# A change to a kernel

A Trainium2 kernel in raw Bass. Each change is traced through the code before it is run; then its result is given, and at the end why.

## The inputs

From the reference program:

~~~python
D_MODEL = 1024
BATCH = 1
SEQ = 256
DEPTH = 1
MEM_LEN = 256
SSM_WIDTH = 512
SSM_GROUP = 16
SSM_GROUPS = SSM_WIDTH // SSM_GROUP
SSM_STATE = 64
DSA_HEADS = 8
DSA_HEAD_DIM = 64
IDX_HEADS = 4
IDX_DIM = 64
IDX_TOPK_MAX = 256
Q_BLOCK = 128
MEM_HEADS = 4
MEM_HEAD_DIM = 128
N_BRANCHES = 3
ROPE_THETA = 10000.0
N_GROUPS = 4
EXPERTS_PER_GROUP = 8
N_EXPERTS = N_GROUPS * EXPERTS_PER_GROUP
TOP_K_EXPERTS = 2
EXPERT_FF = 512
EPS = 1e-6
IN_SPLITS = (SSM_WIDTH, DSA_HEADS * DSA_HEAD_DIM, DSA_HEAD_DIM, DSA_HEAD_DIM, IDX_HEADS * IDX_DIM, IDX_DIM, IDX_HEADS, MEM_HEADS * MEM_HEAD_DIM, N_BRANCHES * D_MODEL)
IN_COLS = sum(IN_SPLITS)
F32 = jnp.float32
DEPTH_2 = 2
SWA_HEADS = 8
SWA_KV_HEADS = 2
SWA_HEAD_DIM = 64
SWA_WINDOW = 128
SWA_BLOCK = 128
GLA_HEADS = 4
GLA_DK = D_MODEL // 2 // GLA_HEADS
GLA_DV = D_MODEL // GLA_HEADS
GLA_GATE_RANK = 16
GLA_TAU = 16.0
GLA_CHUNK = 64
D_FF = 2816
SWA_Q_W = SWA_HEADS * SWA_HEAD_DIM
SWA_KV_W = SWA_KV_HEADS * SWA_HEAD_DIM
def setup_inputs(seed=0):
    out = dict(first_inputs(seed))
    for name, value in second_inputs(seed + 1).items():
        if name != "x":
            out[name + "_2"] = value
    return out
def setup_inputs(seed=0):
    import zlib
    import numpy as np
    out = dict(_drawn_inputs(seed))
    spreads = {}
    factors = {'g_mem': 2.828,
     'lam_re': 8.0,
     'g_q': 3.005,
     'g_k': 4.494,
     'g_qm': 4.674,
     'g_km': 3.171,
     'b_group': 3.103,
     'b_expert': 3.42,
     'ffn1_norm_2': 4.233,
     'mix_norm_2': 3.057,
     'swa_q_norm_2': 8.0,
     'swa_k_norm_2': 8.0,
     'swa_sinks_2': 4.661,
     'gla_gate_bias_2': 2.988,
     'gla_out_norm_2': 6.419,
     'ffn2_norm_2': 5.13}
    for name, (base, spread) in spreads.items():
        noise = np.random.default_rng([zlib.crc32(name.encode()), seed]).standard_normal(out[name].shape)
        drawn = base * np.exp(spread * noise) if base else spread * noise
        out[name] = __import__('jax').numpy.asarray(drawn.astype(out[name].dtype))
    for name, factor in factors.items():
        out[name] = (out[name] * factor).astype(out[name].dtype)
    return out
~~~

## The kernel

This version passes the check below. Parts that the changes do not touch are left out, as marked.

~~~python
from contextlib import ExitStack
import numpy as np
import concourse.bass as bass
from concourse import mybir
F32 = mybir.dt.float32
F32R = mybir.dt.float32r
BF16 = mybir.dt.bfloat16
I32 = mybir.dt.int32
ALU = mybir.AluOpType
ACT = mybir.ActivationFunctionType
AX = mybir.AxisListType.X
P = 128
D = 1024
KB = D // P
SEQ = 256
NT = SEQ // P
# ... lines 17 to 23 left out
EXPERTS = 32
GROUPS = 4
EXPERT_FF = 512
SLOTS = 64
EXTRA_TILES = (2 * SEQ) // (SLOTS + 1)
TILES = EXPERTS + EXTRA_TILES
TRIP_TILES = 8
TRIPS = EXPERTS // TRIP_TILES
GROUP_TILES = 4
# ... lines 33 to 79 left out
    def next(self):
        self.n += 1
        return self.value()
# ... lines 83 to 93 left out
def plan():
    units, shape, tiles, split = Order(), {}, Order(), Order()
    marks = {s: Order() for s in SIGNALS}
    banks, fills, bank_of = [Order() for _ in range(8)], [], {}
# ... lines 98 to 100 left out
    def fill(name, b):
        banks[b].event(name)
        bank_of[name] = b
        fills.append(name)
# ... lines 105 to 130 left out
        for b, (_, hh, t) in zip(into, parts):
# ... lines 132 to 171 left out
    def small(name):
        fill(name, small_bank[0] % 4)
        small_bank[0] += 1
# ... lines 175 to 200 left out
    for t in range(2):
        small(("mqT", t)); small(("mkT", t))
    small_probs("dsa", 1, 4)
    small_scores("mem", 0, 2)
    small_scores("mem", 1, 2)
    small(("dsa", "O", 1))
    small_probs("mem", 0, 2)
# ... lines 208 to 213 stand in the diff
            unit(("up", br, c), 4, 512)
            for t in range(2):
                fill(("up", br, c, t), 4 + 2 * c + t)
    turn("m", (0, 1, 2, 3), rows=True, gained=False, stats=False)
    for c in range(2):
        panel(("wo", c))
        for t in range(2):
            fill(("wo", c, t), 4 + 2 * c + t)
    mark("residual", *(("wo", c, t) for c in range(2) for t in range(2)))
    mark("gained", *(("f", hh, t) for hh in range(2) for t in range(2)))
# ... lines 224 to 234 stand in the diff
    def glu_loop(tag, loop, trips, tail):
# ... lines 236 to 279 left out
        for half in range(2):
# ... lines 281 to 283 left out
    def tile_period(k, up, gate, pick, gathers):
# ... lines 285 to 300 left out
        if up:
# ... lines 302 to 304 left out
        mark("out_hi", (k, 0), (k, 1)); mark("out_split", (k, 0), (k, 1)); mark("scattered", k)
# ... lines 306 to 312 stand in the diff
    mark("gathered_act", *(("first", 0, kb) for kb in range(1, KB, 2)))
    expert_unit(("g", "first")); expert_unit(("u", "first")); expert_unit(("g", "second"))
    fill(("g", "first"), 0); fill(("u", "first"), 1)
    for kb in range(2):
        fill(("G", "first", 1, kb), 2 + kb)
        mark("gathered_act", ("first", 1, kb))
# ... lines 319 to 414 left out
def bass_hybrid_moe_then_swa_gla(nc, A, out):
    units, unit_shape, banks, bank_of, marks, tiles, split = plan()
    unit_names = list(units.at)
    PRE_UNITS = unit_names.index((("wo", 1), 1)) + 1
    with ExitStack() as ctx:
        def sbuf(name, shape, dt=F32):
            return ctx.enter_context(nc.sbuf_tensor(name, shape, dt))
        def semaphore(name):
            return ctx.enter_context(nc.semaphore(name))
# ... lines 424 to 435 left out
        at_yl, y_lo = placed("y_lo", [P, 3, 4, SEQ], F32R)
# ... lines 437 to 441 left out
        x_sb = sbuf("x_sb", [P, NT, D])
        xn = sbuf("xn", [P, NT, D])
# ... lines 444 to 449 left out
        ps = ctx.enter_context(nc.psum_tensor("ps", [P, 8, 512], F32))
# ... lines 451 to 462 left out
        w_route = const(KB * 36).rearrange("p (k n) -> p k n", n=36)
# ... lines 464 to 466 left out
        eps = const(1)
# ... lines 468 to 470 left out
        r_of = {n: const(2) for n in ("mem", "x", "f", "n1", "n2", "n3")}
        comb4 = const(16).rearrange("p (h c) -> p h c", c=4)
        hs = const(40)
# ... lines 474 to 539 left out
        R_OFF = W_SIZE - 2 * UNIT - 8192
        W_r = view_at("W_r", [P, 8192 + 2 * UNIT], at_W + 4 * R_OFF, F32R)
        h_full = area(R_OFF, KB, SEQ)
        junk_f = area(R_OFF + 2048, D)
# ... lines 544 to 557 left out
        h_rows = [b[:, :, :].rearrange("p k s -> p (k s)").rearrange("p (t d) -> p t d", t=2) for b in (a_hi, a_lo)]
        low_g, low_u, sil_e, hid_e = (xn[:, i // 2, 512 * (i % 2):512 * (i % 2) + 512] for i in range(4))
        o = 1664
        before = area(o, P); o += P
# ... lines 562 to 567 left out
        gain_row = area(o, D); o += D
        rt = area(o, 2, 36); o += 72
# ... lines 570 to 586 left out
        slot_weight = area(o, TILES); o += TILES
        place_rows = area(o, 2, SEQ); o += 2 * SEQ
# ... lines 589 to 622 left out
        done = {s: semaphore(s) for s in SIGNALS}
        bank_filled = [semaphore(f"bank_filled{b}") for b in range(8)]
        bank_freed = [semaphore(f"bank_freed{b}") for b in range(8)]
# ... lines 626 to 633 left out
        expert_hi = semaphore("expert_hi")
        expert_lo = semaphore("expert_lo")
# ... lines 636 to 649 left out
        vector_step = semaphore("vector_step")
# ... lines 651 to 657 left out
            def nth(self, signal, event):
                return marks[signal].number(event, self.regs) + 1
            def fills(self, name):
                return banks[bank_of[name]].number(name, self.regs) + 1
            def psum(self, name):
                return ps[:, bank_of[name], :]
# ... lines 664 to 691 left out
            def expert_raw(self, name):
                return moe_raw[tiles.at[name][0] % MOE_RAW]
            def expert_hi(self, name):
                return moe_hi[{"u": 0, "g": 2}[name[0][0]] + name[1]]
            def split_number(self, name):
                return split.number(name, self.regs)
# ... lines 698 to 865 left out
        def _(pe):
            E = Engine(counts_steps=True)
            nth, regs, step = E.nth, E.regs, E.step
            def bank(name):
                b = bank_of[name]
                if banks[b].at[name][0] > 0:
                    pe.wait_ge(bank_freed[b], banks[b].number(name, regs))
                return ps[:, b, :]
            def fill(ins, name):
                ins.then_inc(bank_filled[bank_of[name]], 1)
# ... lines 876 to 915 left out
            def rows_panel(names, fills, lhs=(a_hi, a_lo), fresh=None, meanwhile=None, between=None):
                dst, k0 = [bank(f) for f in fills], 0
                for i, name in enumerate(names):
                    rows_unit(name, fills, dst, lhs, k0, i == 0, i == len(names) - 1, fresh,
                              meanwhile if i == 0 else None)
                    k0 += unit_shape[name][0]
                    if between and i == 0:
                        between()
# ... lines 924 to 1017 left out
            def halves(n):
                return [(n, 0), (n, 1)]
# ... lines 1020 to 1028 left out
            def turn_rows(tag, src=xn):
                for hh in range(2):
                    for t in range(2):
                        pe.wait_ge(done["rows"], nth("rows", (tag, hh, t)))
                        turn_part(tag, hh, t, src)
            def turn_half(tag, hh, signal, event, src=x_sb):
                for t in range(2):
                    pe.wait_ge(done[signal], nth(signal, (event, hh, t)))
                    turn_part(tag, hh, t, src)
            def turn_residual(tag, event):
                for hh in range(2):
                    for t in range(2):
                        pe.wait_ge(done["residual"], nth("residual", (event, hh, t)))
                        turn_part(tag, hh, t, x_sb)
# ... lines 1043 to 1123 left out
            def up(br, c):
                pe.wait_ge(done["branch"], nth("branch", br if br == "ssm" else (br, 1)))
                raw_rows([("up", br, c)], [("up", br, c, t) for t in range(2)], y_full[:, ("ssm", "dsa", "mem").index(br)])
# ... lines 1127 to 1168 left out
            up("ssm", 0)
            dsa_attended(1)
            mem_probs(0)
            up("ssm", 1)
            mem_attended(0)
            mem_probs(1)
# ... lines 1175 to 1192 stand in the diff
                    turn_blocks((*k, "hT", t), [src[:, t, j * P:j * P + P] for j in range(nb)])
            def down(k, acc, nb):
# ... lines 1195 to 1224 left out
            def glu_finish(tag, acc, src, w, following):
# ... lines 1226 to 1237 left out
                down_unit(z, 0, end, acc, closing=[(tag, "acc", 0, t) for t in range(2)])
# ... lines 1239 to 1251 stand in the diff
                kw = dict(skip_group_check=True)
# ... lines 1253 to 1256 left out
                fill(pe.matmul(dst[:, 64:96], ones, member[:, 1], start=False, stop=True, **kw), "ranks")
            def gather(name, kb, releases=False):
                dst = bank(name)
                for half in range(2):
                    for t in range(2):
                        if releases and half == 0 and t == 1:
                            m.then_inc(expert_used, 1)
                        m = pe.matmul(dst[:, half * SEQ:half * SEQ + SEQ], h_rows[half][:, t, kb * P:kb * P + P], pick[:, t, :],
                                      start=half == 0 and t == 0, stop=half == 1 and t == 1, skip_group_check=True)
                fill(m, name)
            def expert_rows(name, group, q, releases=False):
                dst = bank(name)
                for half in range(2):
                    pe.wait_ge(expert_lo, E.split_number((name, half)) + 1)
                    hi, lo = E.expert_hi((name, half)), E.expert_raw((name, half))[1]
                    for k in range(4):
                        a = packed_rows[group][:, 4 * half + k, q, :]
                        m = pe.matmul(dst, a, hi[:, k * 512:k * 512 + 512], start=half == 0 and k == 0, stop=False,
                                      skip_group_check=True)
                        if releases and half == 0 and k == 0:
                            m.then_inc(expert_used, 1)
                        m = pe.matmul(dst, a, lo[:, k * 512:k * 512 + 512], start=False, stop=half == 1 and k == 3,
                                      skip_group_check=True)
                    if half == 0:
                        m.then_inc(expert_used, 1)
                fill(m, name)
# ... lines 1283 to 1298 left out
            def period(k, acc):
                which, q = k
                up, gate = which == "loop" or q < EXTRA_TILES - 1, which == "loop" or q < EXTRA_TILES - 2
# ... lines 1302 to 1308 left out
                kb = 2 * ((q + 1) % GROUP_TILES)
# ... lines 1310 to 1324 left out
                for c in range(2):
                    pe.wait_ge(done["out_split"], nth("out_split", (k, c)))
                    for t in range(2):
                        m = pe.matmul(acc[t][c], spread[:, t * P:t * P + P], out_parts[:, c, :], start=False, stop=False,
                                      skip_group_check=True)
# ... lines 1330 to 1332 left out
            def final_period(acc):
# ... lines 1334 to 1340 left out
                def part(c, half):
# ... lines 1342 to 1348 left out
                def scatter(c):
                    pe.wait_ge(done["out_split"], nth("out_split", (k, c)))
                    for t in range(2):
                        m = pe.matmul(acc[t][c], spread[:, t * P:t * P + P], out_parts[:, c, :], start=False, stop=False,
                                      skip_group_check=True)
# ... lines 1354 to 1365 left out
            def zeroed_sums(tag, releases=None):
                acc = [[bank((tag, "acc", c, t)) for c in range(2)] for t in range(2)]
                for t in range(2):
                    for c in range(2):
                        for q in range(4):
                            m = pe.matmul(acc[t][c][:, q * P:q * P + P], zero_b[:, :], zero_b[:, :], start=q == 0,
                                          stop=False, skip_group_check=True)
                            if releases is not None and t == c == q == 0:
                                m.then_inc(releases, 1)
                return acc
            def experts():
                route()
                pe.wait_ge(done["places"], nth("places", 0))
                dst = bank("token_rows")
# ... lines 1380 to 1383 left out
                fill(m, "token_rows")
                pe.wait_ge(done["row_lo"], nth("row_lo", 1))
# ... lines 1386 to 1391 stand in the diff
                    for t in range(2):
# ... lines 1393 to 1405 stand in the diff
                with pe.Fori(0, TRIPS) as i:
# ... lines 1407 to 1434 left out
            for l in range(LAYERS):
# ... lines 1436 to 1554 left out
                for c in range(2):
                    rows_panel(halves(("pb", c)), [("pb", c, t) for t in range(2)], fresh="o",
                               between=(lambda: turn_half("m2", 0, "rows", "m2", rb)) if c == 1 else None)
                for c in range(2):
                    rows_panel(halves(("wo2", c)), [("wo2", c, t) for t in range(2)], fresh="m2",
                               meanwhile=(lambda: turn_half("m2", 1, "rows", "m2", rb)) if c == 0 else None,
                               between=(lambda: turn_half("n3", 0, "residual", "wo2")) if c == 1 else None)
# ... lines 1562 to 1565 left out
        def _(act):
# ... lines 1567 to 1578 left out
            def hi(name, ahead=0):
# ... lines 1580 to 1582 left out
                act.activation(E.hi_view(name, ahead), E.raw_view(name, ahead), ACT.Copy).then_inc(hi_split, 1)
            def hi1(name):
# ... lines 1585 to 1588 left out
                act.activation(E.pre_halves(name)[0], E.pre_view(name), ACT.Copy).then_inc(pre_hi, 1)
            def copy_out(name, signal_event, dst, src=None, func=ACT.Copy, scale=1.0, signal="evacuated"):
# ... lines 1591 to 1594 left out
                act.activation(dst, p_, func, scale=scale).then_inc(bank_freed[bank_of[name]], 1)
                act.wait_ge(bank_freed[bank_of[name]], fills(name))
                if signal_event is not None:
                    act.sem_inc(done[signal], 1)
            def inverse_root(event, sums, r, n):
                act.activation(r, sums, ACT.Ln, scale=1.0 / n, bias=eps).then_inc(scalar_step, 1)
# ... lines 1601 to 1606 stand in the diff
                    act.wait_ge(scalar_step, step.next())
                inverse_root(tag, st_ss, r_of[tag], D)
            def turned_hi(tag, full=None, to=a_hi, parts=range(2)):
                for hh in parts:
                    for t in range(2):
                        at = (slice(None), slice(4 * hh, 4 * hh + 4), slice(t * P, t * P + P))
                        if full is not None:
                            act.wait_ge(done["gained"], nth("gained", (tag, hh, t)))
# ... lines 1615 to 1619 left out
                        act.activation(to[at], src, ACT.Copy).then_inc(done["turned_hi"], 1)
# ... lines 1621 to 1623 left out
            act.activation(par[:, 3], par[:, 0], ACT.Exp).then_inc(done["ssm_act"], 1)
# ... lines 1625 to 1653 left out
            for i, (n, dst, w) in enumerate((("km", km_sb, 512), ("vm", vm_sb, 512), ("kvi", kvi, 452), ("q", q_sb, 512),
# ... lines 1655 to 1657 left out
                for t in range(2):
                    copy_out((n, t), (n, t), dst[:, t, 0:w], lambda p_: p_[:, 0:w],
                             scale=r_of["mem" if n in ("km", "vm") else "x"][:, t:t + 1])
# ... lines 1661 to 1718 left out
            def exponentials(tag, t, pr, at, n):
                act.wait_ge(done["maxed"], nth("maxed", (tag, t)))
                for h in range(n):
                    ins = act.activation(pr[:, h, :], pr[:, h, :], ACT.Exp, bias=mx[:, at + h:at + h + 1],
                                         accum_out=rs[:, at + h:at + h + 1])
# ... lines 1724 to 1762 left out
            def expert_rounded(name, half, ahead=0, back=6):
                u = (name, half)
                n0 = tiles.at[u][0]
                if n0 == 2:
                    act.wait_ge(unit_used, E.unit_value((("gate", 5), 1)) + 1)
                elif n0 < 4:
                    act.wait_ge(unit_used, PRE_UNITS - 2 + {0: 0, 1: 1, 3: 2}[n0])
                else:
# ... lines 1771 to 1782 stand in the diff
                        act.wait_ge(done["hidden"], nth("hidden", (*prior, t)))
                    act.wait_ge(bank_filled[bank_of[(*k, "g", t)]], fills((*k, "g", t)))
                    p_ = psum((*k, "g", t))[:, 0:w]
                    act.activation(dst[:, t, 0:w], p_, ACT.Silu, scale=r[:, t:t + 1]).then_inc(bank_freed[bank_of[(*k, "g", t)]], 1)
                    act.wait_ge(bank_freed[bank_of[(*k, "g", t)]], fills((*k, "g", t)))
                    act.sem_inc(done["silu"], 1)
            def route():
                act.wait_ge(done["route_in"], nth("route_in", 0))
                act.activation(rts(0, 4), rts(0, 4), ACT.Exp).then_inc(done["route"], 1)
                act.wait_ge(done["route"], nth("route", "exp"))
                act.wait_ge(done["route_in"], nth("route_in", 1))
                act.activation(rts(5, 1), rts(5, 1), ACT.Exp).then_inc(done["route"], 1)
                act.wait_ge(done["route"], nth("route", "expert"))
            def lower_half(event, b, count, dst):
                act.wait_ge(bank_filled[b], count)
                act.activation(dst[0:SLOTS], ps[SLOTS:P, b, :], ACT.Copy).then_inc(done["lower"], 1)
# ... lines 1799 to 1814 left out
                act.sem_inc(done["gathered_act"], 1)
            def period(k):
                which, q = k
                up, gate = ("u", k) in period_units(k), ("g", k) in period_units(k)
                gathers = which == "loop" or q < GROUP_TILES - 1
                kb, group = 2 * ((q + 1) % GROUP_TILES), ((q + 1) // GROUP_TILES + 1) % 2
# ... lines 1821 to 1833 left out
                if up:
                    gated(k)
                for name, ahead in following:
                    expert_rounded(name, 0, ahead)
                    expert_rounded(name, 1, ahead)
                act.wait_ge(done["scattered"], marks["scattered"].number(k, regs))
                output_rounded(k, 0)
# ... lines 1841 to 1852 stand in the diff
                lower_half(("first", "u"), bank_of[("u", "first")], fills(("u", "first")), low_u)
                for kb in range(2):
                    gathered_copy(("G", "first", 1, kb), kb, 1)
                gated("first")
                expert_rounded(("g", "second"), 1, back=4)
                regs["moe"] = 0
                expert_rounded(("u", ("loop", 0)), 0, back=4)
# ... lines 1860 to 1866 left out
                for k in periods("tail"):
                    if k == final_tile:
                        act.wait_ge(expert_used, 6 * TILES - 2)
# ... lines 1870 to 1878 left out
            def glu(tag, dst, tail, r):
# ... lines 1880 to 1896 left out
                for t in range(2):
# ... lines 1898 to 1900 left out
                    ins = act.activation(dst[:, t, 0:tail], psum((*K, "g", 0))[:, t * tail:t * tail + tail], ACT.Silu,
                                         scale=r[:, t:t + 1])
# ... lines 1903 to 1913 left out
            for l in range(LAYERS):
# ... lines 1915 to 1951 left out
                for i in range(2):
                    act.wait_ge(bank_filled[bank_of[("lgT", i)]], fills(("lgT", i)))
                    p_ = psum(("lgT", i))
                    for j in range(2):
                        ins = act.activation(gb_[:, 2 * i + j, :], p_[:, j * SEQ:j * SEQ + SEQ], ACT.Identity,
                                             bias=gate_bias[:, l, 2 * i + j:2 * i + j + 1])
# ... lines 1958 to 2079 left out
        def _(dve):
# ... lines 2081 to 2111 left out
                            dve.sem_inc(done["gained"], 1)
# ... lines 2113 to 2449 left out
            attended("mem", 0, 2)
            lo1((("wo", 0), 0))
            weighted_up(1, 0)
# ... lines 2453 to 2458 stand in the diff
            turned("m")
            lo1((("wo", 1), 1))
            dve.wait_ge(tables_loaded, 16)
            ts(tile_at, iota[:, 0:TILES], float(SLOTS), None, ALU.mult).then_inc(vector_step, 1)
            dve.wait_ge(vector_step, step.next())
            ts(group_at, iota[:, 0:TILE_GROUPS], float(SLOTS * GROUP_TILES), None, ALU.mult).then_inc(vector_step, 1)
# ... lines 2465 to 2471 left out
            ts(p_high, p_col, SLOTS - 0.5, None, ALU.is_ge).then_inc(vector_step, 1)
            dve.wait_ge(vector_step, step.next())
            stt(out=p_base, in0=p_high, scalar=-float(SLOTS), in1=p_col, op0=ALU.mult, op1=ALU.add).then_inc(vector_step, 1)
# ... lines 2475 to 2477 left out
            def residual(tag_of, event, scale=None, parts=range(2)):
                for c in parts:
                    for t in range(2):
                        name = tag_of(c, t)
                        dve.wait_ge(bank_filled[bank_of[name]], fills(name))
                        p_, dst = psum(name), x_sb[:, t, c * 512:c * 512 + 512]
                        if scale is None:
                            tt(dst, dst, p_, ALU.add).then_inc(bank_freed[bank_of[name]], 1)
                            dve.wait_ge(bank_freed[bank_of[name]], fills(name))
                        else:
# ... lines 2488 to 2495 stand in the diff
                    tt(h_full[:, 4 * hh:4 * hh + 4, t * P:t * P + P], psum(name).rearrange("p (k s) -> p k s", s=P),
                       gain["f"][:, 4 * hh:4 * hh + 4].unsqueeze(2).broadcast_to([P, 4, P]), ALU.mult)\
# ... lines 2498 to 2523 stand in the diff
                    p_ = psum((*k, "u", t))[:, 0:w]
                    dve.wait_ge(done["silu"], marks["hidden"].number((*k, t), regs) + 1)
                    ins = stt(out=dst[:, t, 0:w], in0=p_, scalar=weight(t), in1=gate_[:, t, 0:w], op0=ALU.mult, op1=ALU.mult)
                    ins.then_inc(bank_freed[bank_of[(*k, "u", t)]], 1)
                    dve.wait_ge(bank_freed[bank_of[(*k, "u", t)]], fills((*k, "u", t)))
                    dve.sem_inc(done["hidden"], 1)
            def hidden_turned(k, nb):
                for t in range(2):
# ... lines 2532 to 2536 left out
                    dve.sem_inc(done["hidden_turned"], 1)
            def hidden_end(k, dst, gate_, w, weight):
# ... lines 2539 to 2548 left out
                dve.sem_inc(done["hidden"], 1)
            def hidden_end_turned(k, nb):
# ... lines 2551 to 2554 left out
                split_out(p_, hi_, lo_).then_inc(bank_freed[b], 1)
# ... lines 2556 to 2561 stand in the diff
                        op1=ALU.add).then_inc(bank_freed[bank_of[("rt", t)]], 1)
                    dve.wait_ge(bank_freed[bank_of[("rt", t)]], fills(("rt", t)))
                bc = lambda v, n: v.broadcast_to([P, 2, n])
                G, Lx = rt[:, :, 0:4], rt[:, :, 4:36]
                dve.tensor_reduce(rts(1, 1), G, AX, ALU.max).then_inc(vector_step, 1)
                dve.wait_ge(vector_step, step.next())
                tt(rts(0, 4), G, bc(rts(1, 1), 4), ALU.subtract).then_inc(done["route_in"], 1)
                dve.wait_ge(done["route_in"], nth("route_in", 0))
                tt(rts(2, 4), G, bc(rts(1, 1), 4), ALU.is_equal).then_inc(vector_step, 1)
# ... lines 2571 to 2595 left out
                stt(out=rts(3, 32), in0=rts(8, 32), scalar=2 * NEG, in1=rts(3, 32), op0=ALU.mult, op1=ALU.add).then_inc(vector_step, 1)
                dve.wait_ge(vector_step, step.next())
                best(rts(3, 32), rts(5, 1), rts(9, 32))
                tt(member, rts(8, 32), rts(9, 32), ALU.add).then_inc(done["masks"], 1)
# ... lines 2600 to 2605 stand in the diff
                dve.wait_ge(done["route"], nth("route", "expert"))
                ts(rts(7, 1), rts(5, 1), 1.0, None, ALU.add).then_inc(vector_step, 1)
                dve.wait_ge(vector_step, step.next())
                tt(rts(6, 1), rts(6, 1), rts(7, 1), ALU.mult).then_inc(vector_step, 1)
                dve.wait_ge(vector_step, step.next())
                dve.reciprocal(rts(6, 1), rts(6, 1)).then_inc(vector_step, 1)
# ... lines 2612 to 2621 stand in the diff
                name = "ranks"
                dve.wait_ge(bank_filled[bank_of[name]], fills(name))
# ... lines 2624 to 2628 left out
                ts(extra, n, SLOTS + 0.5, None, ALU.is_ge).then_inc(vector_step, 1)
                dve.wait_ge(vector_step, step.next())
                for c in (2, 3):
                    stt(out=extra, in0=n, scalar=c * SLOTS + 0.5, in1=extra, op0=ALU.is_ge, op1=ALU.add).then_inc(vector_step, 1)
# ... lines 2633 to 2636 left out
                tt(shift, upto, extra, ALU.subtract).then_inc(vector_step, 1)
# ... lines 2638 to 2662 left out
            def picked(event, group):
                for t in range(2):
                    a, b = (p_group[:, 2 * t + j, group] for j in range(2))
                    ts(pick[:, t], iota, a, None, ALU.is_equal).then_inc(vector_step, 1)
                    dve.wait_ge(vector_step, step.next())
                    ins = stt(out=pick[:, t], in0=iota, scalar=b, in1=pick[:, t].bitcast(F32), op0=ALU.is_equal, op1=ALU.add)
                    if t == 0:
                        ins.then_inc(vector_step, 1)
                        dve.wait_ge(vector_step, step.next())
                ins.then_inc(done["picked"], 1)
                dve.wait_ge(done["picked"], nth("picked", event))
            def spots():
                for j in range(2):
                    tt(prod, rank[:, 0:2], rts(8 + j, 32), ALU.mult).then_inc(vector_step, 1)
                    dve.wait_ge(vector_step, step.next())
                    dve.tensor_reduce(p_rank[:, :, j:j + 1], prod, AX, ALU.add).then_inc(vector_step, 1)
                    dve.wait_ge(vector_step, step.next())
                ts(p_chunk, p_rank, SLOTS - 0.5, None, ALU.is_ge).then_inc(vector_step, 1)
                dve.wait_ge(vector_step, step.next())
                for c in (2, 3):
                    stt(out=p_chunk, in0=p_rank, scalar=c * SLOTS - 0.5, in1=p_chunk, op0=ALU.is_ge, op1=ALU.add)\
                        .then_inc(vector_step, 1)
                    dve.wait_ge(vector_step, step.next())
                stt(out=p_slot, in0=p_chunk, scalar=-float(SLOTS), in1=p_rank, op0=ALU.mult, op1=ALU.add).then_inc(vector_step, 1)
                dve.wait_ge(vector_step, step.next())
                tt(p_tile, p_place, p_slot, ALU.subtract).then_inc(vector_step, 1)
                dve.wait_ge(vector_step, step.next())
                four = lambda v, n: v.rearrange("p t j -> p (t j)").unsqueeze(2).broadcast_to([P, 4, n])
                tt(slot_hot.rearrange("p t j s -> p (t j) s"), iota[:, 0:SLOTS].unsqueeze(1).broadcast_to([P, 4, SLOTS]),
                   four(p_slot, SLOTS), ALU.is_equal).then_inc(vector_step, 1)
                dve.wait_ge(vector_step, step.next())
                tt(tile_hot.rearrange("p t j s -> p (t j) s"), tile_at.unsqueeze(1).broadcast_to([P, 4, TILES]),
                   four(p_tile, TILES), ALU.is_equal).then_inc(vector_step, 1)
                dve.wait_ge(vector_step, step.next())
                for j in range(2):
                    ins = tt(tile_hot[:, :, j, :], tile_hot[:, :, j, :], rts(6 + j, 1).broadcast_to([P, 2, TILES]), ALU.mult)
                    if j == 0:
                        ins.then_inc(vector_step, 1)
                        dve.wait_ge(vector_step, step.next())
                ins.then_inc(done["spots"], 1)
                dve.wait_ge(done["spots"], nth("spots", 0))
            def late_experts():
                tt(late, upto.unsqueeze(1).broadcast_to([P, 8, EXPERTS]),
                   iota[:, 0:8].unsqueeze(2).broadcast_to([P, 8, EXPERTS]), ALU.is_le).then_inc(vector_step, 1)
                dve.wait_ge(vector_step, step.next())
                dve.tensor_reduce(ex_f, late, AX, ALU.add).then_inc(vector_step, 1)
                dve.wait_ge(vector_step, step.next())
                ts(ex_f, ex_f, EXPERTS - 1.0, None, ALU.min).then_inc(vector_step, 1)
# ... lines 2711 to 2720 stand in the diff
                dve.wait_ge(bank_freed[bank_of[name]], fills(name))
            def gathered(name, event, kb, group):
                evacuate(name, packed_rows[group][:, kb].rearrange("p q (h s) -> p h q s", h=2),
                         psum(name).rearrange("p (h q s) -> p h q s", h=2, q=GROUP_TILES))
                dve.sem_inc(done["gathered"], 1)
            def halves_added(event, b, count, dst):
                dve.wait_ge(done["lower"], nth("lower", event))
                dve.wait_ge(bank_filled[b], count)
                tt(dst[0:SLOTS], ps[0:SLOTS, b, :], dst[0:SLOTS], ALU.add).then_inc(bank_freed[b], 1)
# ... lines 2730 to 2736 left out
            def period(k, tile):
                which, q = k
                up, gate = ("u", k) in period_units(k), ("g", k) in period_units(k)
# ... lines 2740 to 2770 left out
                for c in range(2):
# ... lines 2772 to 2776 left out
                    dve.sem_inc(done["out_split"], 1)
                    if k == final_tile and c == 0:
                        residual(lambda c, t: ("moe", "acc", c, t), "moe", parts=(0,))
                for n, ahead in following:
                    expert_lower(n, 1, ahead // 6 * 4)
                if which == "loop" and q % GROUP_TILES == 2:
                    picked(k, column(regs["moe"] * 2 + (q // GROUP_TILES + 2)))
            def experts():
                route()
                places()
# ... lines 2787 to 2804 stand in the diff
                expert_lower(("g", "second"), 1)
                regs["moe"] = 0
# ... lines 2807 to 2812 stand in the diff
                    for k in periods("loop"):
# ... lines 2814 to 2818 left out
            def glu(tag, dst, gate_, tail, weight, root):
# ... lines 2820 to 2825 left out
                dve.wait_ge(done["rstd"], nth("rstd", root))
# ... lines 2827 to 3199 left out
~~~

## The check

Each version is built for the chip and then run in the instruction-level simulator with its race detector on. The run must end, and the outputs must be finite and agree with the reference within bounds. A version can fail by a data race, a semaphore race, a deadlock, NaN or inf, wrong values, a read of memory that it has not written, or a refusal by the build. The simulator fills memory that was never written with NaN and refuses most reads of bytes that still belong to an earlier tile. The race detector takes semaphore waits and drains, with what follows from them, as order. Queue order serves between TensorE's matmuls and transposes, except in the row-tile case below; on another engine it does not order a compute instruction's write after an earlier compute instruction's read, whatever the distance. It also counts as data races, when nothing orders them, two engines on one PSUM bank and 32-partition quadrant, reads included; two matmuls from different row tiles of one tiling mode into one bank and quadrant; and two Pool instructions in which different Q7 cores both read or both write the same 16 partitions, the cores being counted from each operand's start partition. A wait on an engine's compute instruction covers its earlier compute instructions. Most reads of SBUF or PSUM bytes last written under another tensor's name are refused, padding included.

## Change 1, to the kernel above

~~~diff
--- before.py
+++ after.py
@@ -208,6 +208,8 @@
     small(("mem", "O", 0))
     small_probs("mem", 1, 2)
     small(("mem", "O", 1))
+    for h in range(2):
+        small(("gain_row", h))
     mark("gates", "ssm", "dsa", "mem")
     for i, br in enumerate(("ssm", "dsa", "mem")):
         for c in range(2):
@@ -224,11 +226,9 @@
     mark("rstd", "f")
     for b, (hh, t) in enumerate((hh, t) for hh in range(2) for t in range(2)):
         fill(("fT", hh, t), b)
-    for h in range(2):
-        fill(("gain_row", h), 4 + h)
     mark("route_in", 0, 1); mark("route", "exp", "expert")
     for t in range(2):
-        fill(("rt", t), 6 + t)
+        fill(("rt", t), 4 + t)
     def gate_up(name, tag, w):
         for kh in range(2 if w == 512 else 1):
             unit((name, tag, kh), 4 if w == 512 else 8, w)
@@ -306,7 +306,7 @@
     mark("masks", 0); mark("places", 0); mark("spots", 0); mark("tables", 0)
     mark("normed", 0, 1); mark("row_hi", 0, 1); mark("row_lo", 0, 1)
     mark("picked", ("first", 0), ("first", 1))
-    fill("ranks", 4); fill("token_rows", 5); fill("slot_weights", 4)
+    fill("ranks", 6); fill("token_rows", 7); fill("slot_weights", 6)
     for kb in range(KB):
         fill(("G", "first", 0, kb), kb % 4)
     mark("gathered", *(("first", 0, kb) for kb in range(0, KB, 2)))
@@ -1175,18 +1175,29 @@
             up("dsa", 0)
             mem_attended(1)
             up("dsa", 1)
-            up("mem", 0)
-            up("mem", 1)
-            turn_rows("m")
-            for c in range(2):
-                rows_panel(halves(("wo", c)), [("wo", c, t) for t in range(2)], fresh="m")
-            turn_residual("f", "wo")
             for h in range(2):
                 dst = bank(("gain_row", h))
                 for k in range(4):
                     m = pe.matmul(dst[:, k * P:k * P + P], gain["f"][:, 4 * h + k:4 * h + k + 1].broadcast_to([P, P]), ident,
                                   start=True, stop=True)
                 fill(m, ("gain_row", h))
+            up("mem", 0)
+            up("mem", 1)
+            turn_rows("m")
+            def route_half(hh):
+                pe.wait_ge(done["gained"], nth("gained", ("f", hh, 1)))
+                for t in range(2):
+                    dst = bank(("rt", t)) if hh == 0 else ps[:, bank_of[("rt", t)], :]
+                    for k in range(4 * hh, 4 * hh + 4):
+                        m = pe.matmul(dst[:, 0:36], h_full[:, k, t * P:t * P + P], w_route[:, k, :],
+                                      start=k == 0, stop=k == KB - 1, skip_group_check=True)
+                    if hh == 1:
+                        fill(m, ("rt", t))
+            rows_panel(halves(("wo", 0)), [("wo", 0, t) for t in range(2)], fresh="m")
+            rows_panel(halves(("wo", 1)), [("wo", 1, t) for t in range(2)], fresh="m",
+                       between=lambda: turn_half("f", 0, "residual", "wo"))
+            route_half(0)
+            turn_half("f", 1, "residual", "wo")
             def turn_hidden(k, src, nb):
                 for t in range(2):
                     pe.wait_ge(done["hidden"], nth("hidden", (*k, t)))
@@ -1239,13 +1250,7 @@
                 down_unit(k, 1, full, acc, following)
                 down_unit(z, 1, end, acc, closing=[(tag, "acc", 1, t) for t in range(2)])
             def route():
-                pe.wait_ge(done["gained"], nth("gained", ("f", 1, 1)))
-                for t in range(2):
-                    dst = bank(("rt", t))
-                    for k in range(KB):
-                        m = pe.matmul(dst[:, 0:36], h_full[:, k, t * P:t * P + P], w_route[:, k, :],
-                                      start=k == 0, stop=k == KB - 1)
-                    fill(m, ("rt", t))
+                route_half(1)
                 pe.wait_ge(done["masks"], nth("masks", 0))
                 dst = bank("ranks")
                 ones = one_col.broadcast_to([P, P])
@@ -1386,6 +1391,13 @@
                 pe.wait_ge(done["picked"], nth("picked", ("first", 0)))
                 for kb in range(KB):
                     gather(("G", "first", 0, kb), kb)
+                pe.wait_ge(done["gathered"], nth("gathered", ("first", 0, KB - 2)))
+                pe.wait_ge(done["gathered_act"], nth("gathered_act", ("first", 0, KB - 1)))
+                expert_rows(("g", "first"), 0, 0)
+                expert_rows(("u", "first"), 0, 0, releases=True)
+                pe.wait_ge(done["picked"], nth("picked", ("first", 1)))
+                for kb in range(2):
+                    gather(("G", "first", 1, kb), kb, releases=kb == 0)
                 pe.wait_ge(done["spots"], nth("spots", 0))
                 dst = bank("slot_weights")
                 for j in range(2):
@@ -1393,13 +1405,6 @@
                         m = pe.matmul(dst[0:SLOTS, 0:TILES], slot_hot[:, t, j, :], tile_hot[:, t, j, :],
                                       start=j == 0 and t == 0, stop=j == 1 and t == 1)
                 fill(m, "slot_weights")
-                pe.wait_ge(done["gathered"], nth("gathered", ("first", 0, KB - 2)))
-                pe.wait_ge(done["gathered_act"], nth("gathered_act", ("first", 0, KB - 1)))
-                expert_rows(("g", "first"), 0, 0)
-                expert_rows(("u", "first"), 0, 0, releases=True)
-                pe.wait_ge(done["picked"], nth("picked", ("first", 1)))
-                for kb in range(2):
-                    gather(("G", "first", 1, kb), kb, releases=kb == 0)
                 expert_rows(("g", "second"), 0, 1)
                 pe.sem_inc(done["scattered"], 1)
                 acc = zeroed_sums("moe", expert_used)
@@ -1601,6 +1606,11 @@
                 act.wait_ge(scalar_step, step.next())
                 act.activation(r, r, ACT.Exp, scale=-0.5).then_inc(done["rstd"], 1)
                 act.wait_ge(done["rstd"], nth("rstd", event))
+            def squares(src, junk, c):
+                for t in range(2):
+                    act.activation(junk[:, 0:512], src[:, t, 512 * c:512 * c + 512], ACT.Square,
+                                   accum_out=hs[:, 2 * c + t:2 * c + t + 1]).then_inc(scalar_step, 1)
+                    act.wait_ge(scalar_step, step.next())
             def stats(tag, src, junk):
                 for t in range(2):
                     act.activation(junk, src[:, t, :], ACT.Square, accum_out=st_ss[:, t:t + 1]).then_inc(scalar_step, 1)
@@ -1771,12 +1781,26 @@
                     act.wait_ge(expert_used, E.expert_number(u) + (ahead + 1 - back))
                 act.wait_ge(expert_loaded[n0 % MOE_RAW], E.expert_landed(u, ahead))
                 act.activation(E.expert_hi(u), E.expert_raw(u)[0], ACT.Copy).then_inc(expert_hi, 1)
+            expert_rounded(("g", "first"), 0)
+            act.wait_ge(done["residual"], nth("residual", ("wo", 0, 1)))
+            squares(x_sb, junk_f, 0)
+            act.activation(hs[:, 4:6], hs[:, 0:2], ACT.Identity, scale=1.0 / D, bias=eps).then_inc(scalar_step, 1)
+            act.wait_ge(scalar_step, step.next())
+            expert_rounded(("g", "first"), 1)
             act.wait_ge(done["residual"], nth("residual", ("wo", 1, 1)))
-            stats("f", x_sb, junk_f)
+            squares(x_sb, junk_f, 1)
+            for t in range(2):
+                act.activation(r_of["f"][:, t:t + 1], hs[:, 2 + t:3 + t], ACT.Ln, scale=1.0 / D, bias=hs[:, 4 + t:5 + t])\
+                    .then_inc(scalar_step, 1)
+                act.wait_ge(scalar_step, step.next())
+            act.activation(r_of["f"], r_of["f"], ACT.Exp, scale=-0.5).then_inc(done["rstd"], 1)
+            act.wait_ge(done["rstd"], nth("rstd", "f"))
             for t in range(2):
                 act.wait_ge(done["normed"], nth("normed", t))
-                act.activation(h_rows[0][:, t], xn[:, t], ACT.Copy).then_inc(done["row_hi"], 1)
+                act.activation(h_rows[0][:, t], xn[:, t], ACT.Copy, scale=r_of["f"][:, t:t + 1]).then_inc(done["row_hi"], 1)
                 act.wait_ge(done["row_hi"], nth("row_hi", t))
+            expert_rounded(("u", "first"), 0)
+            expert_rounded(("u", "first"), 1)
             def silu(k, dst, w, prior, r):
                 for t in range(2):
                     if prior is not None:
@@ -1841,12 +1865,8 @@
                 output_rounded(k, 1)
             def experts():
                 route()
-                expert_rounded(("g", "first"), 0)
-                expert_rounded(("g", "first"), 1)
                 for kb in range(1, KB, 2):
                     gathered_copy(("G", "first", 0, kb), kb, 0)
-                expert_rounded(("u", "first"), 0)
-                expert_rounded(("u", "first"), 1)
                 act.wait_ge(done["row_lo"], nth("row_lo", 1))
                 lower_half(("first", "g"), bank_of[("g", "first")], fills(("g", "first")), low_g)
                 expert_rounded(("g", "second"), 0, back=4)
@@ -2453,6 +2473,14 @@
             attended("mem", 1, 2)
             lo1((("wo", 0), 1))
             weighted_up(1, 1)
+            def by_part(v):
+                return v.rearrange("p (s k) -> p k s", k=4)
+            for h in range(2):
+                name = ("gain_row", h)
+                dve.wait_ge(bank_filled[bank_of[name]], fills(name))
+                dve.tensor_copy(gain_row[:, 512 * h:512 * h + 512].rearrange("p (k s) -> p k s", k=4), by_part(psum(name)))\
+                    .then_inc(bank_freed[bank_of[name]], 1)
+                dve.wait_ge(bank_freed[bank_of[name]], fills(name))
             lo1((("wo", 1), 0))
             weighted_up(2, 0)
             weighted_up(2, 1)
@@ -2488,8 +2516,11 @@
                             stt(out=dst, in0=p_, scalar=scale, in1=dst, op0=ALU.mult, op1=ALU.add).then_inc(bank_freed[bank_of[name]], 1)
                             dve.wait_ge(bank_freed[bank_of[name]], fills(name))
                         dve.sem_inc(done["residual"], 1)
-            residual(lambda c, t: ("wo", c, t), "wo")
-            for hh in range(2):
+            def expert_lower(name, half, ahead=0):
+                u = (name, half)
+                dve.wait_ge(expert_hi, E.split_number(u) + (ahead + 1))
+                tt(E.expert_raw(u)[1], E.expert_raw(u)[0], E.expert_hi(u).bitcast(F32), ALU.subtract).then_inc(expert_lo, 1)
+            def gained_columns(hh):
                 for t in range(2):
                     name = ("fT", hh, t)
                     dve.wait_ge(bank_filled[bank_of[name]], fills(name))
@@ -2498,26 +2529,34 @@
                         .then_inc(bank_freed[bank_of[name]], 1)
                     dve.wait_ge(bank_freed[bank_of[name]], fills(name))
                     dve.sem_inc(done["gained"], 1)
-            def by_part(v):
-                return v.rearrange("p (s k) -> p k s", k=4)
-            for h in range(2):
-                name = ("gain_row", h)
+            def gained_rows(c, t):
+                part = slice(512 * c, 512 * c + 512)
+                ins = tt(xn[:, t, part].rearrange("p (k s) -> p k s", k=4), by_part(x_sb[:, t, part]),
+                         gain_row[:, part].rearrange("p (k s) -> p k s", k=4), ALU.mult)
+                if c == 0:
+                    ins.then_inc(vector_step, 1)
+                    dve.wait_ge(vector_step, step.next())
+                else:
+                    ins.then_inc(done["normed"], 1)
+                    dve.wait_ge(done["normed"], nth("normed", t))
+            def residual_part(c, t):
+                name, dst = ("wo", c, t), x_sb[:, t, c * 512:c * 512 + 512]
                 dve.wait_ge(bank_filled[bank_of[name]], fills(name))
-                dve.tensor_copy(gain_row[:, 512 * h:512 * h + 512].rearrange("p (k s) -> p k s", k=4), by_part(psum(name)))\
-                    .then_inc(bank_freed[bank_of[name]], 1)
+                tt(dst, dst, psum(name), ALU.add).then_inc(bank_freed[bank_of[name]], 1)
                 dve.wait_ge(bank_freed[bank_of[name]], fills(name))
-            dve.wait_ge(done["rstd"], nth("rstd", "f"))
-            for t in range(2):
-                for h in range(2):
-                    part = slice(512 * h, 512 * h + 512)
-                    ins = stt(out=xn[:, t, part].rearrange("p (k s) -> p k s", k=4), in0=by_part(x_sb[:, t, part]),
-                              scalar=r_of["f"][:, t:t + 1], in1=gain_row[:, part].rearrange("p (k s) -> p k s", k=4),
-                              op0=ALU.mult, op1=ALU.mult)
-                    if h == 0:
-                        ins.then_inc(vector_step, 1)
-                        dve.wait_ge(vector_step, step.next())
-                ins.then_inc(done["normed"], 1)
-                dve.wait_ge(done["normed"], nth("normed", t))
+                dve.sem_inc(done["residual"], 1)
+            residual_part(0, 0)
+            residual_part(0, 1)
+            gained_rows(0, 0)
+            gained_rows(0, 1)
+            expert_lower(("g", "first"), 0)
+            gained_columns(0)
+            expert_lower(("g", "first"), 1)
+            residual_part(1, 0)
+            gained_rows(1, 0)
+            residual_part(1, 1)
+            gained_columns(1)
+            gained_rows(1, 1)
             def hidden(k, dst, gate_, w, weight):
                 for t in range(2):
                     dve.wait_ge(bank_filled[bank_of[(*k, "u", t)]], fills((*k, "u", t)))
@@ -2556,6 +2595,7 @@
                 dve.wait_ge(bank_freed[b], fills(name))
                 dve.sem_inc(done["hidden_turned"], 1)
             def route():
+                dve.wait_ge(done["rstd"], nth("rstd", "f"))
                 for t in range(2):
                     dve.wait_ge(bank_filled[bank_of[("rt", t)]], fills(("rt", t)))
                     stt(out=rt[:, t], in0=psum(("rt", t))[:, 0:36], scalar=r_of["f"][:, t:t + 1], in1=b_route, op0=ALU.mult,
@@ -2600,6 +2640,12 @@
                 dve.wait_ge(done["masks"], nth("masks", 0))
                 tt(rts(5, 1), rts(5, 1), rts(4, 1), ALU.subtract).then_inc(done["route_in"], 1)
                 dve.wait_ge(done["route_in"], nth("route_in", 1))
+                for t in range(2):
+                    dve.wait_ge(done["row_hi"], nth("row_hi", t))
+                    stt(out=h_rows[1][:, t], in0=xn[:, t], scalar=r_of["f"][:, t:t + 1], in1=h_rows[0][:, t].bitcast(F32),
+                        op0=ALU.mult, op1=ALU.subtract).then_inc(done["row_lo"], 1)
+                    dve.wait_ge(done["row_lo"], nth("row_lo", t))
+            def pair_weights():
                 dve.wait_ge(done["route"], nth("route", "exp"))
                 dve.tensor_reduce(rts(6, 1), rts(0, 4), AX, ALU.add).then_inc(vector_step, 1)
                 dve.wait_ge(vector_step, step.next())
@@ -2612,10 +2658,6 @@
                 dve.wait_ge(vector_step, step.next())
                 tt(rts(7, 1), rts(6, 1), rts(5, 1), ALU.mult).then_inc(vector_step, 1)
                 dve.wait_ge(vector_step, step.next())
-                for t in range(2):
-                    dve.wait_ge(done["row_hi"], nth("row_hi", t))
-                    tt(h_rows[1][:, t], xn[:, t], h_rows[0][:, t].bitcast(F32), ALU.subtract).then_inc(done["row_lo"], 1)
-                    dve.wait_ge(done["row_lo"], nth("row_lo", t))
                 dve.memset(hid_e[SLOTS:P], 0.0).then_inc(vector_step, 1)
                 dve.wait_ge(vector_step, step.next())
             def places():
@@ -2711,10 +2753,6 @@
                 dve.wait_ge(vector_step, step.next())
                 dve.tensor_copy(ex_i, ex_f).then_inc(done["tables"], 1)
                 dve.wait_ge(done["tables"], nth("tables", 0))
-            def expert_lower(name, half, ahead=0):
-                u = (name, half)
-                dve.wait_ge(expert_hi, E.split_number(u) + (ahead + 1))
-                tt(E.expert_raw(u)[1], E.expert_raw(u)[0], E.expert_hi(u).bitcast(F32), ALU.subtract).then_inc(expert_lo, 1)
             def evacuate(name, dst, src):
                 dve.wait_ge(bank_filled[bank_of[name]], fills(name))
                 dve.tensor_copy(dst, src).then_inc(bank_freed[bank_of[name]], 1)
@@ -2787,18 +2825,16 @@
                 picked(("first", 0), slice(0, 1))
                 for kb in range(0, KB, 2):
                     gathered(("G", "first", 0, kb), ("first", 0, kb), kb, 0)
-                expert_lower(("g", "first"), 0)
-                expert_lower(("g", "first"), 1)
-                spots()
                 expert_lower(("u", "first"), 0)
                 expert_lower(("u", "first"), 1)
-                evacuate("token_rows", place_rows.rearrange("p j s -> p (j s)"), psum("token_rows"))
-                evacuate("slot_weights", slot_weight[0:SLOTS], psum("slot_weights")[0:SLOTS, 0:TILES])
                 dve.wait_ge(bank_filled[bank_of[("G", "first", 0, KB - 1)]], fills(("G", "first", 0, KB - 1)))
                 picked(("first", 1), slice(1, 2))
+                pair_weights()
+                spots()
+                evacuate("token_rows", place_rows.rearrange("p j s -> p (j s)"), psum("token_rows"))
                 halves_added(("first", "g"), bank_of[("g", "first")], fills(("g", "first")), low_g)
                 dve.sem_inc(done["summed"], 1)
-                late_experts()
+                evacuate("slot_weights", slot_weight[0:SLOTS], psum("slot_weights")[0:SLOTS, 0:TILES])
                 expert_lower(("g", "second"), 0)
                 halves_added(("first", "u"), bank_of[("u", "first")], fills(("u", "first")), low_u)
                 hidden_rows("first", slice(0, 1))
@@ -2807,6 +2843,7 @@
                 expert_lower(("u", ("loop", 0)), 0)
                 expert_lower(("u", ("loop", 0)), 1)
                 del regs["moe"]
+                late_experts()
                 with dve.Fori(0, TRIPS) as i:
                     regs["moe"] = i
                     step.begin(i, VECTOR_STEPS_MOE)
~~~

### Trace

1. Hunks in order. (a) Plan: `gain_row` fills move from banks 4, 5 to the `small` rotation on banks 0 to 3. (b) `rt` moves from banks 6, 7 to 4, 5. (c) `ranks`, `token_rows`, `slot_weights` move to 6, 7, 6. (d) PE: `gain_row` matmuls move before `up("mem", 0)`; `route_half` splits the routing sum; half of the f transposes go between the units of `wo` 1. (e) PE `route` runs only the second half. (f) `slot_weights` matmuls move after the first expert rows and two gathers. (g) ACT: `squares` into `hs`, split statistics, earlier `expert_rounded` for g and u "first", `scale` on `row_hi`. (h) DVE: early `gain_row` copy into W scratch, interleaved residual and gains, unscaled `xn`, early `expert_lower`. (i) DVE `route` waits `rstd`; `row_lo` scales; `pair_weights` splits off. (j) `spots`, evacuations and `late_experts` move later.

2. Does each bank keep one fill order between plan and PE? Banks 0 to 3: the plan has `small(("mem", "O", 1))`, then gain_row 0 and 1, then `turn("m", (0, 1, 2, 3)...)`, then fT. PE issues `mem_attended(1)`, `up("dsa", 1)`, gain_row, `up("mem", ...)`, `turn_rows("m")`, then fT. The ups use banks 4 to 7, so the orders agree.

3. Banks 4 to 7: wo(0,t) on 4 and 5, wo(1,t) on 6 and 7. rt on 4, 5 follows wo(0,t); `bank(("rt", t))` waits for its release by `residual_part(0, t)`. ranks on 6 follows wo(1,0), token_rows on 7 follows wo(1,1), slot_weights on 6 follows ranks. `bank` waits at each reuse, so no read meets a write here.

4. Is the split rt sum whole? Half 0 runs k 0 to 3 with `start=k == 0`; half 1 runs k 4 to 7 with start False and stop at 7, addressing `ps[:, bank_of[("rt", t)], :]`. Between them PE writes fT(1,t) to banks 2 and 3. The Trainium skill's PSUM page says that a first matmul clears written bits only in its own bank and quadrants, so banks 4 and 5 keep theirs. `fill` is incremented once, on the last. The sum is the former one.

5. Deadlock around `wo` 1? PE, after unit (wo,1),0, waits residual (wo,0,0) and (wo,0,1), met by DVE's first two parts. PE then finishes wo(1,·) and `route_half(0)` waits gained (f,0,1). DVE reaches `gained_columns(0)` after `expert_lower(("g", "first"), 0)`, which needs expert_hi 1. ACT's first `expert_rounded` waits unit_used PRE_UNITS - 2, met once the `wo` 0 units are used, and the weight's landing.

6. Then `expert_lower(("g", "first"), 1)` needs expert_hi 2. ACT gets there after residual (wo,0,1) and unit_used PRE_UNITS - 1, which is unit (wo,1),0. `residual_part(1, ...)` follows; PE has issued those matmuls without needing anything later from DVE. No cycle in printed waits. The loads' own waits are left out.

7. Signals: residual order is (0,0), (0,1), (1,0), (1,1), as marked. gained is (0,0), (0,1), (1,0), (1,1). normed is 0 in `gained_rows(1, 0)` and 1 in `gained_rows(1, 1)`. Split order is g, g, u, u, then g second on both ACT and DVE. The counts match.

8. Arithmetic. `hs[:, 0:2]` holds column half 0 per t, `hs[:, 2:4]` half 1. hs 4 + t = s0/D + eps; Ln takes s1/D plus that, then Exp of -0.5: the same root. xn is now unscaled by r; `row_hi` copies with `scale=r_of["f"]`, `row_lo` forms xn * r - hi. rt still multiplies by r, now after its own wait on `rstd`. Values agree up to rounding. The scalar pointers are [P, 1] fp32, legal on both engines.

9. Writes against earlier reads. xn was read by PE for the m transposes; DVE writes it after wo fills, which follow those transposes. `h_rows[0]` is a_hi, read by PE for wo; ACT writes it only after residual (wo,1,1) and normed. a_lo is written by DVE after its own waits on those fills. x_sb half 0 is squared while half 1 is added: disjoint columns. hs columns are each guarded by scalar_step waits.

10. h_full and junk_f: `area(R_OFF, KB, SEQ)` covers 2048 words and junk_f begins at R_OFF + 2048. Both are now written while PE may still read unit (wo,1),1. Does any unit or expert slot lie there? R_OFF is W_SIZE - 2 * UNIT - 8192, but the placement of the units, `moe_hi` and `packed_rows` is left out. ACT now also rounds u "first" before `route()`, perhaps while PE reads h_full. Its slot waits are gate 5's unit and PRE_UNITS, which name no h_full read. The printed lines show no overlap and do not rule one out.

11. gain_row lies in the W scratch at an offset past 1664 + 128. It is now written before `weighted_up(2, ...)`. The constants `tile_at` and `group_at` were already written before wo finished. `attended("mem", 1, 2)` precedes the copy, so attention is over. What else shares those words is left out.

12. experts() on PE: gathers 0 to 7, g first, u first, wait picked ("first", 1), gathers G 1 on banks 2 and 3, wait spots, slot_weights. DVE: picked ("first", 1) after bank_filled of G KB - 1, then pair_weights, spots, token_rows, halves_added g, slot_weights. ACT's `lower_half` for g needs only bank 0's fill and row_lo. So DVE reaches the slot_weights evacuation with PE able to fill it. The release `m.then_inc` in gather kb 0 still follows u's rows, and the counts of expert_used are unchanged.

13. pair_weights waits "exp" and "expert", and both route_in increments have been issued by then. It writes rts 6 and 7 before `spots` reads `rts(6 + j, 1)`. Its `memset` of hid_e overlays xn part t = 1; ACT's read of xn was waited through row_hi and DVE's own through row_lo. ACT's write of low_g waits row_lo 1. Ordered.

14. late_experts now follows `expert_lower` of u ("loop", 0). Does a loader wait on tables before issuing that tile? Its queue is left out; the tile is a fixed expert, while ex_f is clamped for the late ones. upto and iota are read, and the scratch's sharing is not visible. `regs["moe"]` is deleted before it, and it uses only plain step numbers and nth("tables", 0). No printed wait makes a cycle.

15. Weighing: PSUM order, signal counts, arithmetic and the printed wait chain hold. The riskiest new accesses are the early u "first" rounding and junk_f/h_full in W, with the early gain_row copy next. The first is guarded visibly by `act.wait_ge(unit_used, PRE_UNITS - 2 + {0: 0, 1: 1, 3: 2}[n0])`. An unseen overlap there would show as a data race. The forecast is a pass, with that as the remaining doubt.

Verdict before the run: it passes the check (chance of passing: 66 in 100).

### Result

The version passed the check. It also gave the right result on a Trainium2 chip.

## Why change 1 passed

A near version failed with a data race:

~~~text
RaceCondition: Single-core race (core 0)
WRITE(y_lo) without proper synchronization with prior op READ(y_lo) which is PE instruction #828, but this WRITE is only synchronized with PE instructions through #825.
Prior Instruction I-2237 :  PE Matmult out=[dt.float32@ps_set+1792:[[4096, 128], [1, 256]]] in=[dt.float32r@y_lo_set:[[3072, 128], [1, 256]], dt.float32r@a_lo_set+896:[[2048, 128], [1, 128]]] start_tensor_calc=False stop_tensor_calc=False tile_size=(128, 128) tile_position=(0, 0) 
[cut]
~~~

From that version to this one:

~~~diff
--- before.py
+++ after.py
@@ -2828,9 +2828,9 @@
                 expert_lower(("u", "first"), 0)
                 expert_lower(("u", "first"), 1)
+                dve.wait_ge(bank_filled[bank_of[("G", "first", 0, KB - 1)]], fills(("G", "first", 0, KB - 1)))
                 picked(("first", 1), slice(1, 2))
                 pair_weights()
                 spots()
                 evacuate("token_rows", place_rows.rearrange("p j s -> p (j s)"), psum("token_rows"))
-                dve.wait_ge(bank_filled[bank_of[("G", "first", 0, KB - 1)]], fills(("G", "first", 0, KB - 1)))
                 halves_added(("first", "g"), bank_of[("g", "first")], fills(("g", "first")), low_g)
                 dve.sem_inc(done["summed"], 1)
~~~

A place where this reordering did break is the reuse of `pick`. PE's `gather` reads `pick[:, t, :]` for every `kb`; DVE's `picked(("first", 1), slice(1, 2))` overwrites it. DVE's own copies cover only even `kb`, so they order it after the `kb` 6 gather; the last, `kb` 7, is copied out by ACT.

The line that closes this is `dve.wait_ge(bank_filled[bank_of[("G", "first", 0, KB - 1)]], ...)`, ahead of `picked`. `fill(m, name)` sits on the gather's last matmul, and by the check's stated rule a wait on it covers PE's earlier ones.

The near version had that wait after `picked`, `pair_weights` and `spots`. Its message names PE matmul #828: stationary `a_lo_set+896` is column 7 * 128 of token tile 0 of the low half, and output 1792 is bank 3 plus 256. That is `kb` 7, half 1, t 0. DVE was synchronized only through #825, which fits the end of the `kb` 6 gather. The message as printed does not name the writing instruction; the first `picked` write is the first one that the moved wait no longer precedes, and it writes `pick[:, 0]`, the bytes that #828 reads. The message also shows `pick` to lie in `y_lo`. The earlier kernel had the same wait before `picked`. The deciding rule, a write needs a wait that covers the other engine's earlier read, comes from the message and the check.

The trace in hindsight. The forecast was right. Step 12 held the deciding line, "picked ("first", 1) after bank_filled of G KB - 1", but used it against deadlock and never asked about overwriting `pick` under the `kb` 7 gather.

Step 15 is false in "The first is guarded visibly by" the quoted line: its map has keys 0, 1 and 3 only, while `n0 == 2` waits on `E.unit_value((("gate", 5), 1)) + 1`, as step 10 had noted.

Steps 10, 11 and 14 rested on left-out placements and loads. The simulator pass, with the race detector on, settles those overlap doubts for that check; the right chip result is a separate run.

To carry over. When work is moved around a buffer that one engine refills for another, check that the writer waits on the reader's last use, above all when a third engine copies out that last result.
